# A change to a kernel

A Trainium2 kernel in raw Bass. Each change is traced through the code before it is run; then its result is given, and at the end why.

## The inputs

From the reference program:

~~~python
D_MODEL = 1024
BATCH = 1
SEQ = 512
DEPTH = 2
GRID_W = 64
CTX_LEN = 256
N_EVEN = (DEPTH + 1) // 2
N_ODD = DEPTH // 2
HEAD_DIM = 64
ATTN_HEADS = (D_MODEL // 2) // HEAD_DIM
ATTN_KV_HEADS = ATTN_HEADS // 4
ATTN_GROUP = ATTN_HEADS // ATTN_KV_HEADS
WINDOW = 128
ATTN_BLOCK = 128
ROPE_BASE = 10000.0
HGRN_EXPAND = 128
HGRN_WIDTH = D_MODEL // 2
HGRN_HEADS = HGRN_WIDTH // HGRN_EXPAND
HGRN_DK = HGRN_EXPAND
HGRN_DV = HGRN_EXPAND
CHUNK = 64
RET_HEADS = 4
RET_DK = D_MODEL // RET_HEADS
RET_DV = 2 * RET_DK
RET_BASE = 10000.0
FFN_HIDDEN = -(-8 * D_MODEL // (3 * 256)) * 256
A_Q = ATTN_HEADS * HEAD_DIM
A_KV = ATTN_KV_HEADS * HEAD_DIM
EVEN_PARTS = (('a_q', A_Q), ('a_k', A_KV), ('a_v', A_KV), ('b_q', HGRN_WIDTH), ('b_ff', HGRN_WIDTH),
              ('b_fb', HGRN_WIDTH), ('b_i', HGRN_WIDTH), ('b_g', HGRN_WIDTH))
EVEN_IN = A_Q + 2 * A_KV + 5 * HGRN_WIDTH
EVEN_OUT = A_Q + HGRN_HEADS * HGRN_DV
ODD_OUT = RET_HEADS * RET_DV
EPS = 1e-6
def setup_inputs(seed=0):
    out = dict(first_inputs(seed))
    for name, value in second_inputs(seed + 1).items():
        if name != "x":
            out[name + "_2"] = value
    return out
def setup_inputs(seed=0):
    import zlib
    import numpy as np
    out = dict(_drawn_inputs(seed))
    spreads = {}
    factors = {'norm_g': 3.002,
     'attn_qk_norm_g': 8.0,
     'attn_sink': 8.0,
     'hgrn_out_norm_g': 8.0,
     'hgrn_lb': 8.0,
     'conv_dw_b_2': 11.458,
     'conv_ln_b_2': 20.404,
     'diff_lambda_k2_2': 11.322,
     'post_mix_w_2': 4.056,
     'pre_mlp_w_2': 3.759,
     'post_mlp_w_2': 4.194,
     'conv_ln_w_2': 7.074,
     'diff_lambda_k1_2': 3.797,
     'diff_subln_w_2': 5.852,
     'delta_norm_w_2': 8.0}
    for name, (base, spread) in spreads.items():
        noise = np.random.default_rng([zlib.crc32(name.encode()), seed]).standard_normal(out[name].shape)
        drawn = base * np.exp(spread * noise) if base else spread * noise
        out[name] = jnp.asarray(drawn.astype(out[name].dtype))
    for name, factor in factors.items():
        out[name] = (out[name] * factor).astype(out[name].dtype)
    return out
~~~

## The kernel

This version passes the check below. Parts that the changes do not touch are left out, as marked.

~~~python
from contextlib import ExitStack
import math
import numpy as np
import concourse.bass as bass
from concourse import mybir
ALU = mybir.AluOpType
ACT = mybir.ActivationFunctionType
AXX = mybir.AxisListType.X
F32 = mybir.dt.float32
F32R = mybir.dt.float32r
F16, BF16 = mybir.dt.float16, mybir.dt.bfloat16
U32 = mybir.dt.uint32
P = 128
D = 1024
KD = D // P
CTX, SEQ = 256, 512
T = CTX + SEQ
LAT = slice(CTX, T)
# ... lines 19 to 21 left out
ODD_DK, ODD_DV, ODD_H = 256, 512, 4
HD = 64
CH = 64
D_FF = 4096
CONV_CH, DIFF_W, DELTA_W = 256, 384, 384
CONV_K = 31
IN2 = 2 * CONV_CH + 3 * DIFF_W + 4 * DELTA_W + 24
NEG = -1.0e30
SET = 50
GW = 256
SLOTS = 2
MOD_W = 512
SLOT_W = KD * GW
X0 = 0
H0 = X0 + KD * T
RING0 = H0 + 2 * KD * T
SPLIT0 = RING0 + SLOTS * SLOT_W
# ... lines 39 to 43 left out
M_W = 2 * 48 * 2
SM0 = M0 + M_W
# ... lines 46 to 60 left out
EPS6, EPS5, ZERO, ONE = SM0, SM0 + 1, SM0 + 2, SM0 + 3
COND0 = SM0 + 4
A0 = SM0 + 20
LBV0 = SM0 + 36
SINK0 = SM0 + 44
# ... lines 66 to 72 stand in the diff
    c["ident"] = np.eye(P)
    c["ones"] = np.ones((P, P))
    c["bd"] = (p[:, None] // HD == p[None, :] // HD) * 1.0
    s, q = p[None, :], p[:, None]
    c["wmask"] = np.concatenate([np.where(s >= q, 0, NEG), np.zeros((P, P)), np.where(s <= q, 0, NEG)], 1)
    t = np.arange(SEQ)
    n_freq = HD // 4
    inv = 10000.0 ** (-np.arange(n_freq, dtype=np.float32) / np.float32(n_freq))
    inv = inv.astype(np.float32)
    ang = np.concatenate([(t // GRID_W).astype(np.float32)[:, None] * inv,
                          (t % GRID_W).astype(np.float32)[:, None] * inv], 1).astype(np.float32)
    c["cosA"] = np.cos(ang.astype(np.float64)).T[p % (HD // 2)]
    sign = np.where(p % HD < HD // 2, -1.0, 1.0)[:, None]
    c["sinA"] = np.sin(ang.astype(np.float64)).T[p % (HD // 2)] * sign
    cols = np.arange(T)
    c["scan"] = np.tile(np.where(cols % CH == 0, 0.0, 1.0), (P, 1))
    same = p[:, None] // CH == p[None, :] // CH
    c["tri_fw"], c["tri_bw"] = (same & (p[:, None] <= p[None, :])) * 1, (same & (p[:, None] >= p[None, :])) * 1
    theta = (1.0 / (10000.0 ** np.linspace(0.0, 1.0, ODD_DK // 2))).astype(np.float32)
    ang = (t.astype(np.float32)[:, None] * theta).astype(np.float32).astype(np.float64)
    c["cosR"], c["sinR"] = np.cos(ang).T, np.sin(ang).T
    lg = np.log(1.0 - 2.0 ** (-5.0 - np.arange(ODD_H)))
    for h in range(ODD_H):
        gf, gb = lg[h], lg[ODD_H - 1 - h]
        d = np.arange(7 * P)[None, :] - p[:, None] - 3 * P
        w = np.where(d >= 0, np.exp(gf * np.maximum(d, 0)), 0) + np.where(d <= 0, np.exp(gb * np.maximum(-d, 0)), 0)
        d = np.arange(5 * P)[None, :] - p[:, None] - P
# ... lines 100 to 106 stand in the diff
    c["pairs"] = np.concatenate([b[:, None] // 2 * 2 + 1 - b[:, None] % 2 == b[None, :] for b in blocks], 1) * 1.0
    names = list(c)
    at, off = {}, 0
    for n in names:
        c[n] = np.asarray(c[n])
        at[n] = (off, c[n].shape[1])
        off += c[n].shape[1]
    table = np.concatenate([c[n].astype(np.int32).view(np.float32) if n.startswith("tri_") else
                            c[n].astype(np.float32) for n in names], 1)
    return np.ascontiguousarray(table), at
S0 = H0
DT = IN2 // P
class Chain:
# ... lines 120 to 125 left out
    def wait(self, n=None):
        n = self.n if n is None else n
        if n > 0:
            self.eng.wait_ge(self.sem, n)
# ... lines 130 to 135 left out
class Core:
    def __init__(self, nc, table, at):
# ... lines 138 to 141 left out
        self.parts = [(0, H0, at_word("stream", 0, H0)), (H0, C0, at_word("work", H0, C0)),
                      (C0, ARENA, at_word("kept", C0, ARENA))]
# ... lines 144 to 146 left out
        self.p_halves = at_word("p_halves", PAIR0, PAIR0 + 8 * SEQ, F32R)
        self.u_halves = at_word("u_halves", U0, U0 + 12 * T + 16 * SEQ, F32R)
        self.ps = nc.alloc_psum_tensor("banks", [P, 8, 512], F32)
# ... lines 150 to 153 left out
        self.sets = [[nc.alloc_semaphore(f"stage{r}_{n}") for n in range(SET)] for r in range(3)]
        self.stages = 0
    def sb(self, first, width, rows=P):
        if isinstance(first, int):
            lo, _, part = [p for p in self.parts if p[0] <= first < p[1]][0]
            return part[0:rows, first - lo:first - lo + width]
        return self.parts[2][2][:, bass.ds(first - C0, width)]
    def stream(self, first, width):
        part = self.parts[0][2]
# ... lines 163 to 165 left out
    def h(self, k, low=0):
# ... lines 167 to 169 left out
    def ident(self):
        return self.sb(IDENT0, P)
    def ur(self, first, width):
        return self.u_halves[:, first - U0:first - U0 + width]
    def col(self, c):
        return self.sb(c, 1)
    def const(self, name):
        o, w = self.at[name]
        return self.table[:, o:o + w]
# ... lines 179 to 183 left out
        for _ in range(n):
            self.nc.tensor.matmul(self.ps[0:1, bank, 0:P], self.sb(ONES0, 1), self.ident(), start=True, stop=True)
    def sems(self, n):
        r = self.stages % 3
        if self.stages > 0:
            last = self.sets[(r + 2) % 3]
            self.nc.sync.sem_clear(range(last[0].num, last[0].num + self.used))
        self.used = n
        self.stages += 1
        return self.sets[r][:n]
# ... lines 194 to 197 left out
class Dense:
    def __init__(self, core, w, rhs, k_tiles, groups, col, segs, finish, split=False, widths=None):
        self.core, self.rhs, self.groups, self.col, self.segs, self.finish = core, rhs, groups, col, segs, finish
# ... lines 201 to 211 left out
    def load(self, sp, i, u):
        core, C = self.core, len(self.chunks)
# ... lines 214 to 217 left out
        src = self.w[:, a:b, cols:cols + wd] if isinstance(cols, int) else self.w[:, a:b, bass.ds(cols, wd)]
        s = u % SLOTS
        sp.dma_start(core.slot(s)[:, 0:b - a, 0:wd], src).then_inc(core.ring_ready[s], 16)
# ... lines 221 to 224 left out
    def place(self, u, low):
# ... lines 226 to 248 left out
    def run(self, name, after=None, before=None, side=None):
        core, nc, C, B, G, K = self.core, self.core.nc, len(self.chunks), self.body, self.groups, self.K
# ... lines 251 to 256 left out
        sems = core.sems(11 + early + finish.SEMS + beside + (2 if tiles_ahead else 0) + (1 if lead else 0))
        assert len(sems) == self.core.used
        (group_summed, chunk_used, relu_done, even_free, odd_free, high_done, low_done, rhs_high, rhs_low,
         rhs_used, next_high) = sems[:11]
        if tiles_ahead:
            last_tile, tile_high = sems[-2:]
        if lead:
            next_low, last_tile, tile_high = sems[-3:]
        if before is not None:
            before.take(sems[11:11 + early])
            finish.before = before
        if finish.SEMS:
            finish.take(sems[11 + early:11 + early + finish.SEMS])
# ... lines 270 to 368 left out
        with nc.Block() as block:
# ... lines 370 to 388 left out
            def _(pe):
                def group(i, j, first=False, final=False):
# ... lines 391 to 396 left out
                    for c, (a, b) in enumerate(self.chunks):
                        u = j * C + c
                        pe.wait_ge(low_done, i * B * C + u + 1)
                        high, low = (self.half(u, n).rearrange("p (k n) -> p k n", k=KD) for n in range(2))
# ... lines 401 to 443 left out
                def group_tile(j, k):
# ... lines 445 to 447 left out
                    high, low = (self.place(j, n).rearrange("p (k n) -> p k n", k=KD) for n in range(2))
# ... lines 449 to 463 left out
                def lead_products():
                    pe.wait_ge(free[0], (G // 2 + 1) * 2 * releases)
                    pe.wait_ge(next_low, 1)
                    high, low = (after.place(0, n).rearrange("p (k n) -> p k n", k=KD) for n in range(2))
# ... lines 468 to 613 left out
class Finish:
    SEMS = 0
# ... lines 616 to 620 left out
class ResidualSum(Finish):
    SEMS = 2
# ... lines 623 to 643 left out
    def take(self, sems):
        self.sq_done, self.added = sems
# ... lines 646 to 719 left out
def opening_stage(core, nc, a, x_in, ctx_in, home, following):
# ... lines 721 to 750 left out
    (tables_in, rows_in, tokens_in, rows_turned, tokens_turned, turned_used, smalls, smalls_set, mod0_in, mod1_in, mod2_in,
     mod3_in, rows_summed, rows_copied, mods_turned, bias_added, squared, square_used) = core.sems(18)
    mod_in = (mod0_in, mod1_in, mod2_in, mod3_in)
    with nc.Block() as block:
        @block.sync
        def _(sp):
            for name, o in (("ident", IDENT0), ("ones", ONES0), ("bd", BD0)):
                sp.dma_start(core.sb(o, P), core.const(name)).then_inc(tables_in, 16)
            for dst, src in loads:
                sp.dma_start(dst, src).then_inc(rows_in, 16)
# ... lines 761 to 767 left out
        def _(pe):
# ... lines 769 to 794 left out
            for b in range(12):
# ... lines 796 to 801 left out
                mm.then_inc(tokens_turned, 1)
# ... lines 803 to 809 left out
        def _(dve):
            def bias(g):
# ... lines 812 to 819 left out
            nc.vector.memset(core.col(EIGHTH), HD ** -0.5)
            nc.vector.memset(core.sb(WINDOW0, 33), 0.0).then_inc(smalls_set, 1)
            nc.vector.memset(core.col(EPSD), 1e-6).then_inc(smalls_set, 1)
            dve.wait_ge(smalls_set, 2)
            nc.vector.memset(core.sb(WINDOW0 + 10, 1, HD), 1.0)
# ... lines 825 to 830 stand in the diff
            last.then_inc(turned_used, 1)
            dve.wait_ge(turned_used, 1)
            nc.vector.tensor_scalar(core.sb(SINK0 + 8, 8), core.sb(SINK0, 8), -1.0, None, ALU.mult)
            nc.vector.tensor_tensor(core.sb(LBV0, 4), core.sb(PV0 + ROW_LB + 4, 4), core.sb(PV0 + ROW_LB, 4),
                                    ALU.subtract).then_inc(smalls, 1)
            for b in range(12):
                dve.wait_ge(tokens_turned, b + 1)
# ... lines 838 to 850 left out
        def _(act):
            def leave(g):
                act.wait_ge(rows_summed, g + 1)
                nc.scalar.activation(row(g), row_bank(g), ACT.Copy).then_inc(rows_copied, 1)
# ... lines 855 to 869 left out
            nc.scalar.activation(core.sb(LBV0, 4), core.sb(LBV0, 4), ACT.Sigmoid, scale=-1.0).then_inc(smalls, 1)
class Modulation:
    SEMS = 4
    OPS = 8
    def __init__(self, core, nc, mod_w, first, groups, slots, sums, halves_at):
        self.core, self.nc, self.mod_w, self.first, self.groups = core, nc, mod_w, first, groups
        self.slots, self.sums, self.halves_at = slots, sums, halves_at
        self.before, self.opens = None, False
    def take(self, sems, free):
        self.in0, self.in1, self.step, self.reduced = sems
        self.ready = [self.in0, self.in1]
# ... lines 881 to 903 left out
        core, nc = self.core, self.nc
# ... lines 905 to 926 left out
        nc, core = self.nc, self.core
# ... lines 928 to 948 left out
        core, nc = self.core, self.nc
# ... lines 950 to 954 left out
class QueriesKeys:
    SEMS = Modulation.SEMS + 17
# ... lines 957 to 959 left out
    N, ROWS = 5, 10
    def __init__(self, core, nc, mod):
        self.core, self.nc, self.mod = core, nc, mod
# ... lines 963 to 975 left out
    def take(self, sems, free):
        self.mod.take(sems[:4], free)
        (self.squared, self.square_used, self.rooted, self.rstd_done, self.table_in, self.spread, self.copied, self.scaled,
         self.tables_in, self.swapped_even, self.swapped_odd, self.turned, self.roped, self.kdup_in, self.v_turned, self.mask_in,
         self.std_cleared) = sems[4:]
        self.swapped = [self.swapped_even, self.swapped_odd]
        self.free = free
    def evacuated(self, eng, g):
        eng.wait_ge(self.free[g % 2], 4 + g // 2 * 4 + 4)
    def load(self, sp, at):
        core = self.core
        self.mod.load(sp, at)
        if at == 5:
            sp.wait_ge(self.square_used, self.N)
            sp.dma_start(core.sb(self.table, self.N * P), core.const("spread")[:, 0:self.N * P]).then_inc(self.table_in, 16)
# ... lines 991 to 1014 left out
    def scalar(self, act, at):
        core, nc = self.core, self.nc
# ... lines 1017 to 1021 left out
        if at == 4:
            act.wait_ge(self.square_used, self.N)
            act.wait_ge(self.std_cleared, 1)
            for part, src in ((LAT, core.ps[0:self.ROWS, 6, :]), (slice(0, CTX), core.ps[0:self.ROWS, 7, 0:CTX])):
                nc.scalar.activation(self.std[:, part], src, ACT.Sqrt, bias=core.sb(EPS6, 1, self.ROWS),
                                     scale=1.0 / HD).then_inc(self.rooted, 1)
# ... lines 1028 to 1047 left out
    def sums(self, pe, m):
        core, nc = self.core, self.nc
        pe.wait_ge(self.squared, m + 1)
        place = core.sb(WINDOW0 + 2 * (5 - m), self.ROWS)
# ... lines 1052 to 1055 left out
        core, nc = self.core, self.nc
# ... lines 1057 to 1076 left out
        core, nc = self.core, self.nc
# ... lines 1078 to 1091 left out
        core, nc = self.core, self.nc
# ... lines 1093 to 1108 left out
class Home:
    def __init__(self, core, wide):
        self.core, self.wide, self.quarters = core, wide, 6 if wide else 4
# ... lines 1112 to 1120 left out
    def rows(self, n):
# ... lines 1122 to 1128 left out
        for q, place in enumerate(places):
# ... lines 1130 to 1132 left out
    def root(self, nc, n, bank):
        return nc.scalar.activation(self.rows(n), self.core.ps[:, bank, 0:self.quarters], ACT.Sqrt,
                                    bias=self.core.col(EPS6), scale=1.0 / D)
    def table(self, nc):
        nc.scalar.activation(self.core.sb(ROWS0 + 3 * P, 1), self.core.col(ONE), ACT.Sqrt)
class ShiftNorm:
    SEMS = 13
    POOL = (1, 4)
    paired = False
    def __init__(self, core, nc, segs, gain, shift, scale, home, own=False):
        self.core, self.nc, self.segs, self.gain, self.shift, self.scale = core, nc, segs, gain, shift, scale
# ... lines 1144 to 1146 left out
    def take(self, sems):
        (self.squared, self.square_used, self.summed, self.std_done, self.rstd_done, self.spread, self.gains,
         self.scaled, self.high, self.shifted, self.low, self.pool_low, self.spare) = sems
# ... lines 1150 to 1171 left out
        nc, core = self.nc, self.core
# ... lines 1173 to 1194 left out
    def scalar(self, act):
        core, nc = self.core, self.nc
        act.wait_ge(self.summed, 1)
        self.home.root(nc, 0, 3).then_inc(self.std_done, 1)
        for k in range(KD):
            act.wait_ge(self.scaled, k + 1)
            r = self.ring[k % 4]
            for n, (s, sw) in enumerate(self.segs):
                ins = nc.scalar.activation(core.h(k)[:, s:s + sw], r[:, s:s + sw], ACT.Identity, bias=self.shifts(n, k),
                                           scale=1.0)
# ... lines 1205 to 1210 left out
        core = self.core
# ... lines 1212 to 1218 left out
        core, nc = self.core, self.nc
# ... lines 1220 to 1239 left out
class PlainNorm:
    SEMS = 16
    POOL = (1, 3, 5)
    LAG = 2
    def __init__(self, core, nc, gain, home, post=None):
        self.core, self.nc, self.gain, self.home, self.post = core, nc, gain, home, post
        self.kept = core.sb(Y0, SEQ)
        self.paired = post is not None
    def take(self, sems):
        (self.y_summed, self.y_std, self.y_rstd, self.y_spread, self.scaled, self.moved, self.pool_moved, self.high,
         self.low, self.squared, self.sq_used, self.summed, self.std_done, self.rstd_done, self.spread,
         self.spread_kept) = sems
# ... lines 1252 to 1292 left out
    def scalar(self, act, third_weights=None):
        core, nc = self.core, self.nc
# ... lines 1295 to 1297 left out
        for k in range(KD):
            if self.post:
                self.new_x(act, k)
            nc.scalar.activation(core.h(k)[:, LAT], self.x(k), ACT.Identity, bias=core.col(ZERO),
                                 scale=core.col(self.gain + k)).then_inc(self.high, 1)
# ... lines 1303 to 1314 left out
        core = self.core
# ... lines 1316 to 1332 left out
        core, nc = self.core, self.nc
# ... lines 1334 to 1363 left out
    (summed, std_done, rstd_done, spread, scaled, moved, turned, copied, stored) = core.sems(9)
# ... lines 1365 to 1410 left out
def group_norm(core, nc, name, groups, ones, count, segs, eps, then=None, scratch=T0):
# ... lines 1412 to 1418 left out
    with nc.Block() as block:
# ... lines 1420 to 1422 left out
        def _(act):
            def root(g):
                for n, (s, sw) in enumerate(segs):
# ... lines 1426 to 1428 left out
                    nc.scalar.activation(std[g % 2][:, s:s + sw], core.ps[:, (g % 2) * 2 + n, 0:sw], ACT.Sqrt,
                                         bias=core.col(eps), scale=1.0 / count).then_inc(std_done, 1)
# ... lines 1431 to 1480 left out
def head_norm(core, nc, name, items, pairs, count, segs, eps, then=None, scratch=T0):
# ... lines 1482 to 1486 left out
    rows = reach + R
# ... lines 1488 to 1497 left out
    def place(m, q):
# ... lines 1499 to 1581 left out
def window_stage(core, nc, tiles, kdup, vtok, ident16, mask16):
    steps = [(p, i) for p in range(4) for i in range(6)]
    N = len(steps)
    pr = [core.sb(T0 + b * 1280, 1280) for b in range(2)]
# ... lines 1586 to 1588 left out
     chain_s) = core.sems(11)
# ... lines 1590 to 1618 left out
    with nc.Block() as block:
# ... lines 1620 to 1683 left out
        def _(act):
            def exps(s):
# ... lines 1686 to 1690 left out
                for f in range(2):
                    nc.scalar.activation(pr[s % 2][:, f * L:(f + 1) * L], span(s)[:, f, :], ACT.Exp,
                                         bias=small(s, 1)[:, f:f + 1], scale=HD ** -0.5,
                                         accum_out=small(s, 4)[:, f:f + 1]).then_inc(exped, 1)
# ... lines 1695 to 1708 left out
        def _(dve):
            chain = Chain(dve, chain_s)
# ... lines 1711 to 1746 left out
def gla_stage(core, nc, name):
# ... lines 1748 to 1763 left out
     kd_turned, kd_copied, states_in, states_done, outs_done, out_copied, half_in, chain_s) = core.sems(20)
    runs = [(h, d) for h in range(4) for d in range(2)]
    R = len(runs)
# ... lines 1767 to 1770 left out
    turned = flat[:, 0:T]
# ... lines 1772 to 1775 left out
    with nc.Block() as block:
# ... lines 1777 to 1782 left out
        def _(act):
            def logs(h):
                pair = lambda ap: ap.rearrange("p (d t) -> p d t", t=T)
                src = core.sb(U0 + 10 * T, 8 * T).rearrange("p (d h t) -> p d h t", d=2, t=T)[:, :, h]
                first = (T0, U0 + 18 * T, U0 + 4 * T, U0 + 20 * T)[h]
                nc.scalar.activation(pair(core.sb(first, 2 * T)), src, ACT.Ln, bias=core.col(LBV0 + h),
                                     scale=core.col(LBV0 + 4 + h)).then_inc(lf_done, 1)
            def exps(r):
# ... lines 1791 to 1799 left out
                nc.scalar.activation(KK[r % 2], core.u(10 + 4 * d + h), ACT.Identity, bias=core.col(LBV0 + 4 + h),
                                     scale=core.col(NLBV0 + h)).then_inc(kk_done, 1)
# ... lines 1802 to 1856 left out
        def _(dve):
            chain = Chain(dve, chain_s)
# ... lines 1859 to 1880 left out
            def mask_scores(r):
# ... lines 1882 to 1885 left out
                for e in range(2):
                    part = slice(e * CH, (e + 1) * CH)
# ... lines 1888 to 1929 left out
        def _(pe):
# ... lines 1931 to 1948 left out
            def add(h, c, e):
                rows = slice(e * CH, (e + 1) * CH)
# ... lines 1951 to 1997 left out
class OddHeads(Dense):
# ... lines 1999 to 2008 left out
        core, s = self.core, u % SLOTS
        cols = self.col(0, u)
        sp.dma_start(core.slot(s)[:, 0:KD, 0:GW], self.w[:, 0:KD, cols:cols + GW]).then_inc(core.ring_ready[s], 16)
    def run_heads(self, out0, following, before):
        core, nc, N = self.core, self.core.nc, self.UNITS
# ... lines 2014 to 2016 left out
        sems = core.sems(30 + before.SEMS)
# ... lines 2018 to 2037 left out
        k_high = lambda h, n: core.ur(out0 + 4 * h * SEQ + n * T, T)
# ... lines 2039 to 2046 left out
        with nc.Block() as block:
# ... lines 2048 to 2065 left out
            def _(pe):
                def halves(u):
                    return (core.half(u % SLOTS, n).rearrange("p (k n) -> p k n", k=KD) for n in range(2))
                def by_feature(u, segs):
                    pe.wait_ge(low_done, u + 1)
                    high, low = halves(u)
# ... lines 2072 to 2086 left out
                def by_token(u):
                    pe.wait_ge(low_done, u + 1)
                    high, low = halves(u)
# ... lines 2090 to 2153 left out
            def _(act):
                def high(u):
# ... lines 2156 to 2171 left out
                def root(h):
                    act.wait_ge(sq_used, h + 1)
                    nc.scalar.activation(std, two(core.ps[:, 7, :]), ACT.Sqrt, bias=core.col(EPS6),
                                         scale=1.0 / ODD_DV).then_inc(std_done, 1)
# ... lines 2176 to 2336 left out
def odd_mixer(core, nc, a, lat, heads, following, before, home):
    OUT0 = U0 + 12 * T
    view = lambda n: core.sb(OUT0 + n * SEQ - CTX, T)
# ... lines 2340 to 2345 left out
def u2(core, t):
    return core.sb(U0 + t * SEQ, SEQ)
# ... lines 2348 to 2350 left out
class Convolutions:
    SEMS = 22
# ... lines 2353 to 2359 left out
        self.core, self.nc, self.l, self.a, self.pl = core, nc, l, a, pl
# ... lines 2361 to 2373 left out
    def take(self, sems, free):
        (self.table_in, self.pads, self.gated, self.glu, self.deep_first, self.deep_tap, self.short_first, self.short_tap,
         self.silu_done, self.squared, self.square_used, self.rooted, self.inverted, self.spread, self.scaled,
         self.ln_summed, self.centred, self.ln_squared, self.normed, self.gate_pe, self.gate_dve, self.gate_act) = sems
        self.free = free
# ... lines 2379 to 2396 left out
    def scalar(self, act, at):
        core, nc, l = self.core, self.nc, self.l
        if at == 2:
# ... lines 2400 to 2403 left out
            for q in range(2):
                act.wait_ge(self.glu, q + 1)
                nc.scalar.activation(self.cv[q], self.hb[q][:, 0:SEQ], ACT.Identity, bias=core.col(PV0 + ROW_DWB + 2 * l + q),
                                     scale=self.weight(0, q)).then_inc(self.deep_first, 1)
# ... lines 2408 to 2444 left out
        if at == 11:
# ... lines 2446 to 2451 left out
            nc.scalar.activation(self.ln_root, core.ps[:, 4, :], ACT.Sqrt, bias=core.col(EPS5),
                                 scale=1.0 / CONV_CH).then_inc(self.rooted, 1)
# ... lines 2454 to 2465 left out
        core, nc, pl = self.core, self.nc, self.pl
# ... lines 2467 to 2493 left out
    def vector(self, dve, at):
        core, nc, l = self.core, self.nc, self.l
# ... lines 2496 to 2524 left out
        for _ in range(self.DEEP.get(at, 0)):
# ... lines 2526 to 2534 left out
        if at == 9:
            dve.wait_ge(self.rooted, 1)
            nc.vector.reciprocal(self.std, self.std).then_inc(self.inverted, 1)
# ... lines 2538 to 2546 left out
        if at == 11:
            dve.wait_ge(self.rooted, 2)
            nc.vector.reciprocal(self.ln_root, self.ln_root).then_inc(self.inverted, 1)
            dve.wait_ge(self.inverted, 2)
# ... lines 2551 to 2553 left out
    def tensor(self, pe, j):
        core, nc = self.core, self.nc
# ... lines 2556 to 2586 left out
        for m in self.SPREADS.get(j, ()):
            if m == 0:
                pe.wait_ge(self.table_in, self.LOADS)
                pe.wait_ge(self.inverted, 1)
# ... lines 2591 to 2602 left out
class DeltaPlan:
    def __init__(self, core):
        o = S0
        def take(w):
            nonlocal o
            o += w
            return core.sb(o - w, w)
        self.kt, self.vt = take(4 * DELTA_W), take(4 * DELTA_W)
        self.cum = [core.sb(X0 + 6 * T + d * P, P) for d in range(2)]
        self.pairs = take(7 * P)
        self.beta, self.g, self.gsum, self.eg, self.ekd = [core.sb(X0 + 7 * T + n * 48, 48) for n in range(5)]
        self.gl, self.nbge, self.sp, self.r = [core.sb(M0 + n * 48, 48) for n in range(4)]
        self.dtb, self.al = core.sb(A0, 12), core.sb(LBV0, 12)
        self.u, self.s = [take(1024) for _ in range(3)], [take(512), take(512)]
        self.level = [take(512) for _ in range(3)]
        self.x, self.pt, self.bm = take(512), take(512), [take(512), take(512)]
        self.run = []
        for _ in range(2):
            self.run.append({n: take(w) for n, w in (("d", 512), ("vn", 256), ("s", 256))})
# ... lines 2622 to 2630 stand in the diff
        self.vt_diff = take(4 * DIFF_W)
# ... lines 2632 to 2649 stand in the diff
    mat = lambda ap, n=4: ap.rearrange("p (o n) -> p o n", o=1).broadcast_to([P, n, ap.shape[1]])
    cols = lambda t, h, d: t.rearrange("p (c n) -> p c n", n=12)[:, :, d * 6 + h]
    cc = lambda c: slice(c * P, (c + 1) * P)
    ch = lambda c: slice(c * HD, (c + 1) * HD)
    two = lambda e: slice(e * 2 * P, (e + 1) * 2 * P)
    level_bank, x_bank, prep_bank, out_bank = (core.ps[:, b, :] for b in range(4))
# ... lines 2656 to 2658 left out
    score_bank = lambda m: core.ps[:, 5 + m, :]
    turn_bank = core.ps[:, 7, 0:2 * P]
    weigh_bank = lambda hh: core.ps[hh, 7, 2 * P:3 * P]
    level_of = lambda h, lv: h * LV + lv
    turn_of = lambda h, lv, e: 2 * (h * (LV - 1) + lv - 1) + e
# ... lines 2664 to 2676 left out
        return pl.u[h % 3][:, d * 512 + c * P:d * 512 + (c + 1) * P]
    def half(h):
        return slice((h % 2) * HD, (h % 2 + 1) * HD)
    def order(d):
        return range(4) if d == 0 else range(3, -1, -1)
# ... lines 2682 to 2688 stand in the diff
        s, odd = divmod(t + 2 - lag, 2)
        return s if odd == 0 and 0 <= s < N else None
    kv_bank = lambda b: core.ps[:, (4, 3, 1)[b % 3], :]
    kv_at = lambda b: c4(pl.kt if b < 3 else pl.vt)[:, :, (b % 3) * P:(b % 3 + 1) * P]
    with nc.Block() as block:
# ... lines 2694 to 2702 stand in the diff
                hh = half(h)
                q, k = u2(core, 13 + h // 2), u2(core, 16 + h // 2)
                if step == 0:
                    if h:
                        pe.wait_ge(at_done, 2 * h)
# ... lines 2708 to 2711 left out
                for c in range(4):
                    if step < 2:
                        g = cols(pl.gsum, h, step)[:, c:c + 1].broadcast_to([P, P])
                        mm = nc.tensor.transpose(prep_bank[:, cc(c)], g, core.ident())
# ... lines 2716 to 2731 left out
            def turn(h, lv, e):
                pe.wait_ge(u_done, level_of(h, lv))
                if turn_of(h, lv, e) == 0:
                    pe.wait_ge(kv_copied, 6)
# ... lines 2736 to 2741 left out
            def products(h, lv):
                pe.wait_ge(pt_copied, h * (LV - 1) + lv)
# ... lines 2744 to 2756 left out
            def values(h, n):
                if n == 0:
                    pe.wait_ge(u_done, level_of(h, LV - 1) + 1)
# ... lines 2760 to 2801 left out
            def behind(h, lv):
                if h < H - 1 and lv in (1, 2, 4, 5):
                    prepare(h + 1, (1, 2, 4, 5).index(lv))
                if h:
                    if lv in (1, 4):
                        states_seen(h - 1, (1, 3)[lv // 4])
                    if lv in (2, 5):
                        results(h - 1, (1, 3)[lv // 5])
                    if lv == 3:
                        values(h - 1, 2)
                    if lv == 5:
# ... lines 2813 to 2832 stand in the diff
                    if s:
                        pe.wait_ge(out_done, s)
                else:
                    pe.wait_ge(turned_copied, 2 * s + 1)
                for j in range(2):
                    mm = nc.tensor.transpose(turn_bank[:, cc(j)], pl.both[s % 2][:, cc(2 * part + j)], core.ident())
                mm.then_inc(turned, 1)
            def weigh(s):
                h, i = steps[s]
                pe.wait_ge(turned_copied, 2 * s + 2)
# ... lines 2843 to 2845 left out
                mm.then_inc(weighted, 1)
# ... lines 2847 to 2855 left out
            def turn_kv(b):
                if b >= 3:
                    pe.wait_ge(kv_copied, b - 2)
                for c in range(4):
                    mm = nc.tensor.transpose(kv_bank(b)[:, cc(c)], u2(core, 16 + b)[:, cc(c)], core.ident())
                mm.then_inc(tokens_turned, 1)
            prepare(0, 0)
            for b in range(3):
                for q in range(4):
                    mm = nc.tensor.transpose(core.ps[:, 5 + b, cc(q)], u2(core, 10 + b)[:, cc(q)], core.ident())
                mm.then_inc(tokens_turned, 1)
# ... lines 2867 to 2878 left out
            pe.wait_ge(v_copied, 3)
            pe.wait_ge(loads_in, 96)
# ... lines 2881 to 2902 left out
        def _(act):
            def row_exp(h, d):
                act.wait_ge(prep_in, 4 * h + d + 1)
                nc.scalar.activation(pl.run[d]["qg"][h % 3][half(h)], prep_bank[half(h)], ACT.Exp).then_inc(row_read, 1)
            def low_exp(h, d):
                at = pl.run[d]["at"][h % 3]
                act.wait_ge(low_done, 2 * h + d + 1)
                nc.scalar.activation(at, at, ACT.Exp).then_inc(at_exp, 1)
            def decay_exp(h):
                e = pl.run[0]["d"]
                act.wait_ge(e_ready, h + 1)
                nc.scalar.activation(e, e, ACT.Exp, scale=-1.0).then_inc(e_exp, 1)
# ... lines 2915 to 2922 left out
            def kept(h, lv, e):
                act.wait_ge(u_turned, turn_of(h, lv, e) + 1)
                nc.scalar.activation(packed(pl.x[:, two(e)], lv), kept_blocks(lv), ACT.Copy).then_inc(x_done, 1)
            def pairs_copy(h, lv):
                act.wait_ge(pt_done, level_of(h, lv) + 1)
                nc.scalar.activation(pl.pt, level_bank, ACT.Copy).then_inc(pt_copied, 1)
            def outputs(h):
                hh = half(h)
                act.wait_ge(o_done, h + 1)
                nc.scalar.activation(u2(core, 19 + h // 2)[hh], out_bank[hh], ACT.Copy).then_inc(o_copied, 1)
            def copy_kv(b):
# ... lines 2934 to 2951 stand in the diff
                nc.scalar.activation(second, second, ACT.Copy, scale=sc(s, 7, 1)).then_inc(rescaled, 1)
            def copy(s, part):
                act.wait_ge(turned, 2 * s + part + 1)
                if part == 0 and s >= 2:
                    act.wait_ge(weighted, s - 1)
                nc.scalar.activation(pl.at[s % 2][:, two(part)], turn_bank, ACT.Copy).then_inc(turned_copied, 1)
            def out(s):
                h, i = steps[s]
                act.wait_ge(weighted, s + 1)
                nc.scalar.activation(u2(core, 4 + h // 2)[half(h), cc(i)], weigh_bank(half(h)), ACT.Copy).then_inc(out_done, 1)
# ... lines 2962 to 2973 left out
            act.wait_ge(lam_s, 1)
            nc.scalar.activation(core.sb(GX0 + 32, 2), core.sb(GX0 + 32, 2), ACT.Exp).then_inc(lam_s, 1)
            exps(0)
            for t in range(slots):
# ... lines 2978 to 2990 left out
                if step_at(t, 1) is not None:
                    s = step_at(t, 1)
                    exps(s)
                    if s in split_at:
                        split(split_at[s])
                if lv == 0 and h > 1:
                    outputs(h - 2)
                if h < H - 1 and lv in (1, 2, 3):
                    prepare(h + 1, lv - 1)
# ... lines 3000 to 3009 stand in the diff
                nc.gpsimd.tensor_tensor(c4(pl.bm[d]), mat(pl.cum[1 - d]), bc(cols(pl.beta, h, d), P),
                                        ALU.mult).then_inc(betas_in, 1)
            def betas_sum(h):
                pool.wait_ge(betas_in, 3 * h + 2)
# ... lines 3014 to 3023 left out
            def operands(h, d):
                R = pl.run[d]
                kt = c4(pl.kt)[:, :, h * HD:(h + 1) * HD]
                vt = c4(pl.vt)[:, :, h * HD:(h + 1) * HD]
                if h == 0:
                    pool.wait_ge(kv_copied, 6)
# ... lines 3030 to 3033 left out
            def identity(h):
                nc.gpsimd.tensor_copy(pl.u[h % 3].rearrange("p (c n) -> p c n", n=P),
                                      mat(core.ident(), 8)).then_inc(u_ready, 1)
            def masked_level(h, lv):
                m = level_of(h, lv)
                if lv == 0:
                    pool.wait_ge(s_ready, h + 1)
                if m >= 3:
# ... lines 3042 to 3048 stand in the diff
            betas_sum(0)
            scale_decay(0)
            pool.wait_ge(loads_in, 96)
            for lv in range(2):
# ... lines 3053 to 3059 stand in the diff
                        masked_level(h, lv + 2)
                    elif h < H - 1:
                        masked_level(h + 1, lv + 2 - LV)
                    if h < H - 1:
# ... lines 3064 to 3069 left out
                            mask_at(h + 1, 0)
                        if lv == 3:
                            scale_decay(h + 1)
                            mask_at(h + 1, 1)
                        if lv == 4:
# ... lines 3075 to 3090 stand in the diff
                for n in range(2):
                    chain(nc.vector.tensor_tensor(pl.lamp[:, n * DD:(n + 1) * DD], l4[:, 2 * n], l4[:, 2 * n + 1], ALU.mult))
                chain.wait()
                nc.vector.reduce_sum(core.sb(GX0 + 32, 2), pl.lamp.rearrange("p (n d) -> p n d", d=DD), AXX).then_inc(lam_s, 1)
                chain(nc.vector.tensor_scalar(core.col(SUBG), core.col(PV0 + ROW_SUB + l), 1.0 - lam0, None, ALU.mult))
            def lambdas_difference():
                dve.wait_ge(lam_s, 2)
                chain(nc.vector.tensor_tensor(core.col(NLAM), core.col(GX0 + 33), core.col(GX0 + 32), ALU.subtract))
                chain.wait()
# ... lines 3100 to 3111 stand in the diff
                chain.wait()
                nc.vector.tensor_scalar(sc(s, 7, 1), sc(s, 7, 1), core.col(NLAM), None, ALU.mult).then_inc(inverted, 1)
            def subtract(s):
                dve.wait_ge(rescaled, s + 1)
                if s >= 2:
                    dve.wait_ge(turned, 2 * s - 2)
                nc.vector.scalar_tensor_tensor(out=pl.both[s % 2], in0=pl.pr[s % 2][:, 0:SEQ], scalar=sc(s, 6, 1),
                                               in1=pl.pr[s % 2][:, SEQ:], op0=ALU.mult, op1=ALU.add).then_inc(subtracted, 1)
# ... lines 3120 to 3123 left out
            def low(h, d):
                R = pl.run[d]
# ... lines 3126 to 3135 left out
            def queries(h, d):
                hh, qg = half(h), pl.run[d]["qg"][h % 3]
                nc.vector.tensor_tensor(qg[hh], qg[hh], u2(core, 13 + h // 2)[hh], ALU.mult).then_inc(qg_done, 1)
# ... lines 3139 to 3148 left out
            def update(h, lv):
# ... lines 3150 to 3153 left out
                else:
                    dve.wait_ge(xu_done, h * (LV - 1) + lv)
# ... lines 3156 to 3182 left out
            def copy_v(b):
                dve.wait_ge(tokens_turned, b + 1)
                nc.vector.tensor_copy(pl.vt_diff.rearrange("p (q c) -> p q c", c=DIFF_W)[:, :, b * P:(b + 1) * P],
                                      core.ps[:, 5 + b, :].rearrange("p (q c) -> p q c", c=P)).then_inc(v_copied, 1)
# ... lines 3187 to 3198 left out
            dve.wait_ge(loads_in, 96)
# ... lines 3200 to 3250 left out
def second_layer(core, nc, a, l, lat, plain, into, following, home, before, y):
    view = lambda t: lat_view(core, t)
# ... lines 3253 to 3255 left out
    pl = DeltaPlan(core)
# ... lines 3257 to 3260 left out
    head_norm(core, nc, "sub_dn", [(view(4 + t), view(4 + t), SUBG, None) for t in range(3)] +
              [(view(19 + t), view(19 + t), PV0 + ROW_DN + l, view(22 + t)) for t in range(3)],
              True, HD, lat, EPSD, then=out)
# ... lines 3264 to 3281 left out
    core = Core(nc, table, at)
# ... lines 3283 to 3327 left out
    before = PlainNorm(core, nc, PV0 + ROW_PREMIX, narrow)
    for l in range(2):
        before = second_layer(core, nc, a, l, lat, plain, into[l], into[1] if l == 0 else None, narrow, before, y)
# ... lines 3331 to 3352 left out
~~~

## The check

Each version is built for the chip and then run in the instruction-level simulator with its race detector on. The run must end, and the outputs must be finite and agree with the reference within bounds. A version can fail by a data race, a semaphore race, a deadlock, NaN or inf, wrong values, a read of memory that it has not written, or a refusal by the build. The simulator fills memory that was never written with NaN and refuses most reads of bytes that still belong to an earlier tile. The race detector takes semaphore waits and drains, with what follows from them, as order. Queue order serves between TensorE's matmuls and transposes, except in the row-tile case below; on another engine it does not order a compute instruction's write after an earlier compute instruction's read, whatever the distance. It also counts as data races, when nothing orders them, two engines on one PSUM bank and 32-partition quadrant, reads included; two matmuls from different row tiles of one tiling mode into one bank and quadrant; and two Pool instructions in which different Q7 cores both read or both write the same 16 partitions, the cores being counted from each operand's start partition. A wait on an engine's compute instruction covers its earlier compute instructions. Most reads of SBUF or PSUM bytes last written under another tensor's name are refused, padding included.

## Change 1, to the kernel above

~~~diff
--- before.py
+++ after.py
@@ -66,7 +66,9 @@
 NLBV0 = SM0 + 60
 EIGHTH, SUBG, NLAM = SM0 + 76, SM0 + 77, SM0 + 78
 GX0 = SM0 + 80
-WINDOW0, EPSD = SM0 + 120, SM0 + 156
+WINDOW0, EPSD, QSCALE0 = SM0 + 120, SM0 + 156, SM0 + 157
+DIFF_DIM, DIFF_STACK = 32, 96
+SLOPES = [2.0 ** -2, 2.0 ** -4, 2.0 ** -6, 2.0 ** -8, 2.0 ** -1, 2.0 ** -3]
 def constants():
     p = np.arange(P)
     c = {}
@@ -100,7 +102,7 @@
         wc = np.exp(gf * (d + CTX)) + np.exp(gb * (SEQ - d))
         c[f"ret{h}"] = np.concatenate([w, wc], 1) * ODD_DK ** -0.5
     c["spread"] = (p[:, None] == 2 * (np.arange(6 * P)[None, :] // P) + np.arange(6 * P)[None, :] % P // HD) * 1.0
-    c["dist16"] = np.abs(p[:, None] - (np.arange(7 * P)[None, :] - 3 * P)).astype(np.float16).view(np.float32)
+    c["dist"] = np.abs(p[:, None] - (np.arange(7 * P)[None, :] - 3 * P)) * 1.0
     c["cum_fw"] = (p[:, None] <= p[None, :]) * 1.0
     c["cum_bw"] = (p[:, None] >= p[None, :]) * 1.0
     blocks = [p // (1 << lv) for lv in range(7)]
@@ -825,6 +827,9 @@
             nc.vector.memset(core.sb(WINDOW0 + 11, 1)[HD:P], 1.0)
             nc.vector.memset(core.col(WINDOW0 + 22 + 5), 1.0)
             nc.vector.memset(core.sb(EPSD, 1, 32), 1e-5)
+            for h in range(6):
+                rows = slice((h % 2) * HD, (h % 2 + 1) * HD)
+                nc.vector.memset(core.sb(QSCALE0 + h // 2, 1)[rows], -DIFF_DIM ** -0.5 / SLOPES[h])
             dve.wait_ge(rows_turned, 1)
             for t, n in enumerate(heights):
                 last = nc.vector.tensor_copy(core.sb(PV0 + t * P, n), core.ps[:, t, 0:n])
@@ -2622,9 +2627,7 @@
             self.run[-1].update({n: [take(512) for _ in range(3)] for n in ("at", "qg")})
             self.run[-1].update({n: [take(256), take(256)] for n in ("rv", "kd")})
         self.at = [take(SEQ), take(SEQ)]
-        self.dist = take(7 * P // 2)
-        self.dist16 = self.dist.bitcast(F16)
-        self.si = [take(P // 2).bitcast(F16) for _ in range(2)]
+        self.dist, k_high = take(7 * P), take(SEQ)
         self.lamv, self.lamp = take(4 * 32), take(2 * 32)
         assert o <= C0
         o = PAIR0 + 8 * SEQ
@@ -2632,18 +2635,16 @@
         self.pr = [take(2 * SEQ), take(2 * SEQ)]
         assert o <= ARENA
         self.both = [u2(core, 2), u2(core, 3)]
-        part = lambda n: core.p_halves[:, n * SEQ:(n + 1) * SEQ]
-        self.high = [[part(4 * n + t) for t in range(2)] for n in range(2)]
-        self.low = [[part(4 * n + 2 + t) for t in range(2)] for n in range(2)]
+        self.high = [u2(core, DT).bitcast(F32R), k_high.bitcast(F32R)]
+        part = lambda n: core.p_halves[0:DIFF_STACK, n * SEQ:(n + 1) * SEQ]
+        self.stack = [[[part(4 * b + 2 * m + n) for n in range(2)] for m in range(2)] for b in range(2)]
 def mixer_stage(core, nc, a, l, pl):
-    LV, H, DD = 7, 6, 32
-    scale = DD ** -0.5
+    LV, H, DD = 7, 6, DIFF_DIM
     lam0 = 0.8 - 0.6 * math.exp(-0.3 * l)
-    slopes = [2.0 ** -2, 2.0 ** -4, 2.0 ** -6, 2.0 ** -8, 2.0 ** -1, 2.0 ** -3]
     (prep_in, row_read, diff_done, low_done, high_done, e_ready, qg_done, at_exp, e_exp, betas_in, e_scaled, at_masked,
      s_ready, at_done, ops_done, u_ready, level_masked, pt_done, pt_copied, xu_done, u_done, u_turned, x_done, seen, rv_done,
      vn_sum, vn_copied, ds_done, s_done, o_done, o_copied,
-     lam_s, tokens_turned, v_copied, slope_made, pair_high, pair_low, scored, maxed, exped, inverted, rescaled,
+     lam_s, tokens_turned, v_copied, stack_in, pair_high, pair_low, scored, maxed, exped, inverted, rescaled,
      subtracted, turned, turned_copied, weighted, out_done, chain_s, loads_in, kv_copied) = core.sems(50)
     c4 = lambda ap: ap.rearrange("p (c n) -> p c n", c=4)
     bc = lambda ap, w: ap.rearrange("p (c o) -> p c o", o=1).broadcast_to([P, 4, w])
@@ -2682,7 +2683,8 @@
     steps = [(h, i) for h in range(6) for i in range(4)]
     N = len(steps)
     slots = LV * (H + 1)
-    split_at = {1: 1, 9: 2}
+    split_at = {1: 1, 11: 2}
+    STACKED = 16 * 12
     sc = lambda s, c, w=2: core.sb(GX0 + (s % 2) * 8 + c, w)
     tiles_of = lambda n, t: u2(core, 4 + 3 * n + t)
     def step_at(t, lag):
@@ -2694,9 +2696,21 @@
         @block.sync
         def _(sp):
             sp.dma_start(pl.pairs, core.const("pairs")).then_inc(loads_in, 16)
-            sp.dma_start(pl.dist, core.const("dist16")).then_inc(loads_in, 16)
+            sp.dma_start(pl.dist, core.const("dist")).then_inc(loads_in, 16)
             for n, name in enumerate(("diff_lambda_q1_2", "diff_lambda_k1_2", "diff_lambda_q2_2", "diff_lambda_k2_2")):
                 sp.dma_start(pl.lamv[:, n * 32:(n + 1) * 32], a[name][l].partition_broadcast(P)).then_inc(loads_in, 16)
+            for h in range(H):
+                t = h // 2
+                sp.wait_ge(pair_low, 2 * t + 2)
+                if h >= 2:
+                    sp.wait_ge(scored, 8 * (h - 1))
+                parts = [(pl.high[n].bitcast(F32), tiles_of(n, t)) for n in range(2)]
+                for m in range(2):
+                    mp = (2 * h + m) % 4
+                    for n, (high, low) in enumerate(parts):
+                        for place, src in enumerate(((low, high, high), (high, low, high))[n]):
+                            sp.dma_start(pl.stack[h % 2][m][n][place * DD:(place + 1) * DD].bitcast(F32),
+                                         src[mp * DD:(mp + 1) * DD]).then_inc(stack_in, 16)
         @block.tensor
         def _(pe):
             def prepare(h, step):
@@ -2813,20 +2827,12 @@
                         results_of_states(h - 1)
             def scores(s):
                 h, i = steps[s]
-                if s:
-                    pe.wait_ge(exped, 2 * s)
-                pe.wait_ge(slope_made, h + 1)
+                pe.wait_ge(stack_in, STACKED * (h + 1))
                 for m in range(2):
-                    nc.tensor.matmul(score_bank(m), pl.si[h % 2], pl.dist16[:, 3 * P - i * P:3 * P - i * P + SEQ], start=True,
-                                     stop=False)
-                pe.wait_ge(pair_low, 2 * (h // 2) + 2)
-                for n, (q, k) in enumerate(((pl.low[0], pl.high[1]), (pl.high[0], pl.low[1]), (pl.high[0], pl.high[1]))):
-                    for m in range(2):
-                        mp = 2 * h + m
-                        pp = slice((mp % 4) * DD, (mp % 4 + 1) * DD)
-                        mm = nc.tensor.matmul(score_bank(m), q[mp // 4 % 2][pp, i * P:(i + 1) * P], k[mp // 4 % 2][pp, :],
-                                              start=False, stop=(n == 2))
-                mm.then_inc(scored, 1)
+                    if s:
+                        pe.wait_ge(maxed, 2 * s - 1 + m)
+                    q, k = pl.stack[h % 2][m]
+                    nc.tensor.matmul(score_bank(m), q[:, i * P:(i + 1) * P], k, start=True, stop=True).then_inc(scored, 1)
             def turn_step(s, part):
                 if part == 0:
                     pe.wait_ge(subtracted, s + 1)
@@ -2934,18 +2940,17 @@
                 act.wait_ge(tokens_turned, 3 + b + 1)
                 nc.scalar.activation(kv_at(b), c4(kv_bank(b)), ACT.Copy).then_inc(kv_copied, 1)
             def split(t):
-                if t == 2:
-                    act.wait_ge(scored, 8)
+                if t:
+                    act.wait_ge(stack_in, STACKED * 2 * t)
                 for n in range(2):
-                    nc.scalar.activation(pl.high[n][t % 2], tiles_of(n, t), ACT.Copy,
-                                         scale=(scale, 1.0)[n]).then_inc(pair_high, 1)
+                    nc.scalar.activation(pl.high[n], tiles_of(n, t), ACT.Copy,
+                                         scale=(core.col(QSCALE0 + t), 1.0)[n]).then_inc(pair_high, 1)
             def exps(s):
-                act.wait_ge(maxed, s + 1)
-                if s >= 2:
-                    act.wait_ge(subtracted, s - 1)
                 for m in range(2):
-                    nc.scalar.activation(pl.pr[s % 2][:, m * SEQ:(m + 1) * SEQ], score_bank(m), ACT.Exp,
-                                         bias=sc(s, 2 + m, 1), scale=1.0, accum_out=sc(s, 4 + m, 1)).then_inc(exped, 1)
+                    p = pl.pr[s % 2][:, m * SEQ:(m + 1) * SEQ]
+                    act.wait_ge(maxed, 2 * s + m + 1)
+                    nc.scalar.activation(p, p, ACT.Exp, bias=sc(s, 2 + m, 1), scale=-1.0,
+                                         accum_out=sc(s, 4 + m, 1)).then_inc(exped, 1)
             def rescale(s):
                 act.wait_ge(inverted, s + 1)
                 second = pl.pr[s % 2][:, SEQ:]
@@ -3000,10 +3005,6 @@
             outputs(H - 1)
         @block.gpsimd
         def _(pool):
-            def slope(h):
-                if h >= 2:
-                    pool.wait_ge(scored, 4 * (h - 1))
-                nc.gpsimd.tensor_scalar(pl.si[h % 2], core.ident(), -slopes[h], None, ALU.mult).then_inc(slope_made, 1)
             def betas(h, d):
                 if h:
                     pool.wait_ge(e_scaled, h)
@@ -3042,7 +3043,6 @@
                     pool.wait_ge(pt_done, m - 2)
                 nc.gpsimd.tensor_tensor(c4(pl.level[m % 3]), c4(pl.s[h % 2]), mat(pl.pairs[:, cc(lv)]),
                                         ALU.mult).then_inc(level_masked, 1)
-            slope(0)
             identity(0)
             for d in range(2):
                 betas(0, d)
@@ -3053,7 +3053,6 @@
                 masked_level(0, lv)
             mask_at(0, 0)
             mask_at(0, 1)
-            slope(1)
             for h in range(H):
                 for lv in range(LV):
                     if lv + 2 < LV:
@@ -3075,16 +3074,15 @@
                             identity(h + 1)
                     if lv in (2, 3):
                         operands(h, lv - 2)
-                    if h < H - 2 and lv == 6:
-                        slope(h + 2)
         @block.vector
         def _(dve):
             chain = Chain(dve, chain_s)
             def split(t):
                 for n in range(2):
                     dve.wait_ge(pair_high, 2 * t + n + 1)
-                    nc.vector.scalar_tensor_tensor(out=pl.low[n][t % 2], in0=tiles_of(n, t), scalar=(scale, 1.0)[n],
-                                                   in1=pl.high[n][t % 2].bitcast(F32), op0=ALU.mult,
+                    x = tiles_of(n, t)
+                    nc.vector.scalar_tensor_tensor(out=x.bitcast(F32R), in0=x, scalar=(core.col(QSCALE0 + t), 1.0)[n],
+                                                   in1=pl.high[n].bitcast(F32), op0=ALU.mult,
                                                    op1=ALU.subtract).then_inc(pair_low, 1)
             def lambdas():
                 l4 = pl.lamv.rearrange("p (n d) -> p n d", d=DD)
@@ -3100,12 +3098,15 @@
                 chain(nc.vector.tensor_scalar(core.col(NLAM), core.col(NLAM), -lam0, None, ALU.add))
                 chain.wait()
             def top(s):
-                dve.wait_ge(scored, s + 1)
+                h, i = steps[s]
+                far = pl.dist[:, 3 * P - i * P:3 * P - i * P + SEQ]
                 if s >= 2:
                     dve.wait_ge(subtracted, s - 1)
-                chain(nc.vector.reduce_max(sc(s, 0), core.ps[:, 5:7, :], AXX))
-                chain.wait()
-                nc.vector.tensor_scalar(sc(s, 2), sc(s, 0), -1.0, None, ALU.mult).then_inc(maxed, 1)
+                for m in range(2):
+                    dve.wait_ge(scored, 2 * s + m + 1)
+                    nc.vector.tensor_tensor_reduce(out=pl.pr[s % 2][:, m * SEQ:(m + 1) * SEQ], in0=score_bank(m), in1=far,
+                                                   scale=SLOPES[h], scalar=3.0e38, op0=ALU.add, op1=ALU.min,
+                                                   accum_out=sc(s, 2 + m, 1)).then_inc(maxed, 1)
             def invert(s):
                 dve.wait_ge(exped, 2 * s + 2)
                 chain(nc.vector.reciprocal(sc(s, 6), sc(s, 4)))
~~~

### Trace

1. The diff in order.
 - Constants: `QSCALE0 = SM0 + 157`, `DIFF_DIM`, `DIFF_STACK = 96`, `SLOPES`.
 - Table: `dist16` (fp16) becomes `dist` (fp32, 896 columns).
 - Opening stage: six DVE memsets into columns `QSCALE0..+2`.
 - Plan: `dist` 896 words, new `k_high`, `si` gone; `high` moves to `u2(core, DT)` and `k_high`; `p_halves` becomes `stack[b][m][n]` on 96 rows.
 - Mixer: `stack_in` replaces `slope_made`; `split_at` 9 becomes 11; SP gains 12 stacking DMAs per head.
 - PE `scores`: one K=96 matmul per map, `scored` twice per step, waits on `maxed`.
 - ACT `split` and `exps`: pointer scale; exp in place in `pr`.
 - Pool: `slope` removed with its calls.
 - DVE `split`: low part written in place; `top`: `tensor_tensor_reduce` from PSUM into `pr`, `maxed` twice per step.

2. `QSCALE0`. Columns 157 to 159 lie past EPSD at 156. What follows in the map is left out. For h=0..5 the memsets cover rows 0-63 and 64-127 of three columns, so all 128 rows are written. The readers are in a later stage. Tile t holds maps `mp % 4` of heads 2t and 2t+1, 64 rows each, so the scale rows match.

3. Arithmetic. Is the sign right? The PE gives -qk·scale/slope. `top` adds `dist`, multiplies by slope and takes the min, giving -score and -max. `exps` computes exp(-1·p + bias) = exp(score - max). `far` at column 3P-iP+c holds |p+iP-c|, as the old matmul read it. `((low, high, high), (high, low, high))[n]` yields low·high + high·low + high·high. The values agree. One PSUM input beside one SBUF input is allowed for VectorE.

4. Space in the work part. From H0: 3072 for kt/vt, 896, 3072, 1024, 1536, 2048, two runs of 5120, 1024 for `at`, 896 + 512, 192 = 24512 words. The ring ends 16384 past H0; if four halves of 2048 follow, the end is 24576, leaving 64 words (256 bytes). C0's line is left out, so `assert o <= C0` cannot be closed exactly. `stack` uses indices 0..7 of the 8·SEQ words, exactly full.

5. `u2(core, DT)`, DT = 3224 // 128 = 25. That tile held the last 24 projection columns; `beta` and `g` have their own place at `X0 + 7*T`. No printed mixer line reads tile 25, and `split` fills all 128 rows before any read. Unprinted readers are not guessed at.

6. In-place low. Does `out(s)` overwrite low before stacking? `out` for head 2t writes rows 0-63 of tile 4+t; head 2t+1's stack reads rows 64-127. Head 2t's own DMAs are meant to finish before its `scores`. The DVE write follows ACT's read by `dve.wait_ge(pair_high, 2 * t + n + 1)`. The rows do not clash, given that the stack wait holds.

7. PSUM banks 5 and 6. Scores step s, m=0 waits for `maxed` 2s-1, which is `top(s-1)` m=0; m=1 waits for 2s. At s=1 these are 1 and 2. For s=0 `pe.wait_ge(v_copied, 3)` clears the earlier use. `exps` no longer reads PSUM, so removing the `exped` wait is covered. `pr[s % 2]`: `top` waits for `subtracted` s-1, which covers step s-2; ACT follows through `maxed`. These close.

8. Deadlock. `split(1)` waits for 384, heads 0 and 1, whose DMAs need only `pair_low` 2. `split(2)` after exps(11) waits for 768, including head 3, which needs `scored` 16, that is scores(7). Head 4 needs `pair_low` 6 and `scored` 24, that is scores(11). No cycle shows.

9. `stack_in` counts. Each head issues 2 maps × 2 operands × 3 places = 12 DMAs, 192 in all, matching `STACKED = 16 * 12`. By hand:
 - h=0: `sp.wait_ge(pair_low, 2)`, then 12 DMAs, sum 192.
 - h=1: t=0, so again `pair_low` 2, already met; `if h >= 2` is false. Twelve more DMAs go out at once, possible sum 384.
 - PE, head 0: `pe.wait_ge(stack_in, STACKED * (h + 1))`, that is 192.
 
 Can head 1's increments meet the 192? Nothing on SP waits for head 0's DMAs to land before head 1's are issued. The Trainium skill's DMA page says completion is not FIFO per issuing engine, and that a shared semaphore can reach a threshold through a later DMA's early engine completions. So head 1's increments can stand in for missing ones of head 0, and the matmul on `pl.stack[0][0]` is not ordered after its writes.

10. Does a later head have the same gap? h=2 waits for `scored` 8 and `pair_low` 4; the latter follows `split(1)`, which waited for 384, so all of heads 0 and 1 had landed. h=3 waits for `pair_low` 4 and `scored` 16, both independent of head 2's landing. PE's wait for 576 can thus be met partly by head 3's DMAs. h=5 against head 4 is alike. The full-count waits, 384 and 768, are sound, because nothing later is issued before that full count has landed: h=2 needs `split(1)`, h=4 needs `split(2)`.

11. Contrast with the other DMA semaphores. `loads_in` is awaited only at 96, all six loads. The opening stage gives `mod0_in` to `mod3_in` one semaphore each, and `ring_ready[s]` is per slot. Each printed wait there avoids a partial count of an open set; `stack_in` at 192 does not.

12. DMA targets: `place * DD` starts at 0, 32 and 64, dim 0 only, inside 96 rows. Reuse of `stack[h % 2]` for h≥2 waits for `scored` 8(h-1), all eight matmuls of head h-2. That part holds.

13. Weighing. Values, banks and progress trace well; the `C0` and `SM0` limits rest on unseen lines. The firm fault is the partial wait on `stack_in` at 192 with 384 increments in flight, present on every schedule as an unordered pair. It appears first as a wait that different increments can meet, a semaphore race, with a data race on `stack` as its consequence. The forecast is a failure by semaphore race.

Verdict before the run: it fails with a semaphore race (chance of passing: 12 in 100).

### Result

The version failed with a semaphore race.

~~~text
SemaphoreRace: PE (I-18704) waits for semaphore $186 stage1_34 >= 192, which can be met by SP (I-18527) (incremented it to 16), SP (I-18528) (incremented it to 32), SP (I-18529) (incremented it to 48), SP (I-18530) (incremented it to 64), SP (I-18531) (incremented it to 80), SP (I-18532) (incremented it to 96), SP (I-18533) (incremented it to 112), SP (I-18534) (incremented it to 128), SP (I-18535) (incremented it to 144), SP (I-18536) (incremented it to 160), SP (I-18537) (incremented it to 176), SP (I-18538) (incremented it to 192) and also by SP (I-18531) (incremented it to 80), SP (I-18532) (incremented it to 96), SP (I-18533) (incremented it to 112), SP (I-18534) (incremented it to 128), SP (I-18535) (incremented it to 144), SP (I-18536) (incremented it to 160), SP (I-18537) (incremented it to 176), SP (I-18538) (incremented it to 192), SP (I-18540) (incremented it to 208), SP (I-18
~~~

## Trying a fix

Steps 9 and 10 found this: PE's wait for 192 on `stage1_34` is `stack_in`, and SP (I-18540), incrementing to 208, belongs to head 1; the message is cut after it. SP must await earlier heads before each head; `core.sems(50)` already fills `SET`.

~~~diff
--- before.py
+++ after.py
@@ -2702,4 +2702,6 @@
             for h in range(H):
                 t = h // 2
+                if h:
+                    sp.wait_ge(stack_in, STACKED * h)
                 sp.wait_ge(pair_low, 2 * t + 2)
                 if h >= 2:
~~~

Each head's twelve increments now come after SP's wait for the full total of the earlier heads, so 192, 576 and 960 can each be met in one way only, as can 384, 768 and 1152. The new wait needs only DMAs already issued, so it adds no cycle. No semaphore or space is added. What remains is a second fault hidden by the first, perhaps in banks, left-out space limits or values. Chance of passing: 82 in 100.

The patched version passed the check.

The run confirms that ordering SP's batches clears the semaphore race and that no second fault hid behind it in the simulator; the patched version was not run on a chip. The fault is cured with more order than needed. "SP must await" is too strong: `stack_in` split by parity into two semaphores would also serve and would let head 1's DMAs overlap head 0's. That needs a larger `SET`, for which free semaphores are not shown. At h=2 and h=4 `split` already supplies the order.

## Why change 1 failed

The deciding rule is on the Trainium skill's DMA page: DMAs from one issuing engine need not complete in issue order, so two in flight on one semaphore can fill each other's count. Before the change no DMA wrote the query and key operands that `scores` read; it waited on `exped`, `slope_made` and `pair_low`, raised by ACT, Pool and DVE instructions. The distance table did come by DMA, under PE's wait for all 96 of `loads_in`. A chip could be harmed too: the page records stale data read after just such a shared count, so the matmul could read unlanded rows of `stack`. Not run.

The trace in hindsight. The forecast of a semaphore race was right. Steps 9 and 10 decided it, and both hold.

Step 4's fit rested on a guess, "if four halves of 2048 follow", and on the unprinted line of `C0`; steps 2 and 5 rested on left-out map lines and readers. The waits on `ring_ready` and on `mod0_in` to `mod3_in`, on which step 11 leans, are left out. The patched version keeps that layout and passes, so in the simulator these doubts and the arithmetic, bank and deadlock questions of steps 3, 7 and 8 are settled. The second gap of step 10, heads 2 to 5, is closed by the same added wait.

To carry over. When a change makes one semaphore count several batches of DMAs, check for each intermediate threshold whether the next batch can be issued before the DMAs which that threshold counts have landed; if it can, its increments can stand in for missing ones.
